# Ordering in the Vector engine's handling of the first two modulation vectors (bias step and finish step)

A Trainium2 kernel in raw Bass, reviewed for correctness before it was run.

## The reference

~~~python
import math
import jax
import jax.numpy as jnp
from jax import lax
import numpy as np
D_MODEL = 1024
BATCH = 1
SEQ = 256
DEPTH = 2
GROUP_WIDTH = D_MODEL // 2
D_MIX = 3 * GROUP_WIDTH
ATTN_HEADS = 4
ATTN_HEAD_DIM = GROUP_WIDTH // (2 * ATTN_HEADS)
Q_BLOCK = 128
SSD_HEAD_DIM = 64
SSD_HEADS = GROUP_WIDTH // SSD_HEAD_DIM
SSD_GROUPS = 2
SSD_STATE = 128
SSD_CONV = 4
SSD_CHUNK = 128
SSD_XBC = GROUP_WIDTH + 2 * SSD_GROUPS * SSD_STATE
SC_WIDTH = GROUP_WIDTH
SC_CONV = 3
D_FF = 2816
N_EXPERTS = 8
TOP_K = 2
D_FF_EXPERT = 3584
MOE_BLOCK = 256
EPS = 1e-6
QK_WIDTH = ATTN_HEADS * 2 * ATTN_HEAD_DIM
IN_WIDTHS = (QK_WIDTH, QK_WIDTH, ATTN_HEADS * 2 * ATTN_HEAD_DIM,
             GROUP_WIDTH, SSD_XBC, SSD_HEADS,
             SC_WIDTH, SC_WIDTH, SC_WIDTH)
IN_COLS = sum(IN_WIDTHS)
IN_SPLITS = tuple(int(v) for v in np.cumsum(IN_WIDTHS)[:-1])
kernel_name = 'hymba_style_diffattn_ssd_shortconv_moe'
def rms_norm(x, g):
    xf = x.astype(jnp.float32)
    y = xf * lax.rsqrt(jnp.mean(xf * xf, axis=-1, keepdims=True) + EPS)
    return (y * g.astype(jnp.float32)).astype(x.dtype)
def gated_group_rmsnorm(y, z, g, groups):
    v = y.astype(jnp.float32) * jax.nn.silu(z.astype(jnp.float32))
    shp = v.shape
    v = v.reshape(shp[:-1] + (groups, shp[-1] // groups))
    v = v * lax.rsqrt(jnp.mean(v * v, axis=-1, keepdims=True) + EPS)
    return v.reshape(shp) * g.astype(jnp.float32)
def causal_depthwise_conv(u, w):
    k, ch = w.shape
    return lax.conv_general_dilated(
        u, w[:, None, :].astype(u.dtype), window_strides=(1,), padding=((k - 1, 0),),
        dimension_numbers=('NWC', 'WIO', 'NWC'), feature_group_count=ch)
def diff_attention(q, k, v, lam):
    b, s, h, _, d = q.shape
    nq = s // Q_BLOCK
    qb = jnp.moveaxis(q.reshape(b, nq, Q_BLOCK, h, 2, d), 1, 0)
    key_pos = jnp.arange(s)
    scale = d ** -0.5
    def block(args):
        q_blk, blk_idx = args
        scores = jnp.einsum('bqhmd,bkhmd->bhmqk', q_blk, k).astype(jnp.float32) * scale
        q_pos = blk_idx * Q_BLOCK + jnp.arange(Q_BLOCK)
        causal = key_pos[None, :] <= q_pos[:, None]
        p = jax.nn.softmax(jnp.where(causal, scores, -jnp.inf), axis=-1)
        p_diff = p[:, :, 0] - lam * p[:, :, 1]
        return jnp.einsum('bhqk,bkhe->bqhe', p_diff.astype(v.dtype), v)
    out = lax.map(block, (qb, jnp.arange(nq)))
    return jnp.moveaxis(out, 0, 1).reshape(b, s, h, 2 * d)
def ssd_chunked_scan(xh, dt, a, bm, cm):
    b, s, h, p = xh.shape
    g, n = bm.shape[2], bm.shape[3]
    r = h // g
    L = SSD_CHUNK
    nc = s // L
    x = xh.reshape(b, nc, L, g, r, p)
    dt = dt.reshape(b, nc, L, g, r)
    bm = bm.reshape(b, nc, L, g, n)
    cm = cm.reshape(b, nc, L, g, n)
    a_cum = jnp.cumsum(dt * a.reshape(g, r), axis=2)
    xdt = x * dt[..., None]
    causal = jnp.tril(jnp.ones((L, L), dtype=bool))[:, :, None, None]
    seg = a_cum[:, :, :, None] - a_cum[:, :, None, :]
    decay = jnp.exp(jnp.where(causal, seg, -jnp.inf))
    cb = jnp.einsum('bclgn,bcsgn->bclsg', cm, bm)
    y_diag = jnp.einsum('bclsgr,bcsgrp->bclgrp', decay * cb[..., None], xdt)
    decay_to_end = jnp.exp(a_cum[:, :, -1:] - a_cum)
    states = jnp.einsum('bclgn,bclgrp->bcgrpn', bm, xdt * decay_to_end[..., None])
    chunk_decay = jnp.exp(a_cum[:, :, -1])
    def step(carry, inp):
        st, dec = inp
        return carry * dec[..., None, None] + st, carry
    init = jnp.zeros((b, g, r, p, n), xh.dtype)
    _, prev = lax.scan(step, init, (jnp.moveaxis(states, 1, 0), jnp.moveaxis(chunk_decay, 1, 0)))
    prev = jnp.moveaxis(prev, 0, 1)
    y_off = jnp.einsum('bclgn,bcgrpn->bclgrp', cm, prev) * jnp.exp(a_cum)[..., None]
    return (y_diag + y_off).reshape(b, s, h, p)
def hybrid_mixer(h, layer_idx, w_in, w_out, lambda_qk, attn_subln, conv_w, conv_b,
                 dt_bias, a_log, d_skip, ssd_norm_g, sconv_w):
    b, s, _ = h.shape
    f32 = jnp.float32
    q, k, v, z, xbc, dt, gate_b, gate_c, u = jnp.split(h @ w_in, IN_SPLITS, axis=-1)
    q = q.reshape(b, s, ATTN_HEADS, 2, ATTN_HEAD_DIM)
    k = k.reshape(b, s, ATTN_HEADS, 2, ATTN_HEAD_DIM)
    v = v.reshape(b, s, ATTN_HEADS, 2 * ATTN_HEAD_DIM)
    lam_init = 0.8 - 0.6 * math.exp(-0.3 * layer_idx)
    lq = lambda_qk.astype(f32)
    lam = jnp.exp(jnp.sum(lq[0] * lq[1])) - jnp.exp(jnp.sum(lq[2] * lq[3])) + lam_init
    attn = diff_attention(q, k, v, lam)
    attn = (rms_norm(attn, attn_subln) * (1.0 - lam_init)).reshape(b, s, GROUP_WIDTH)
    xbc = jax.nn.silu(causal_depthwise_conv(xbc, conv_w) + conv_b)
    xs, bm, cm = jnp.split(xbc, (GROUP_WIDTH, GROUP_WIDTH + SSD_GROUPS * SSD_STATE), axis=-1)
    dt = jax.nn.softplus(dt.astype(f32) + dt_bias.astype(f32))
    a = -jnp.exp(a_log.astype(f32))
    xh = xs.reshape(b, s, SSD_HEADS, SSD_HEAD_DIM).astype(f32)
    ys = ssd_chunked_scan(xh, dt, a,
                          bm.reshape(b, s, SSD_GROUPS, SSD_STATE).astype(f32),
                          cm.reshape(b, s, SSD_GROUPS, SSD_STATE).astype(f32))
    ys = (ys + d_skip.astype(f32)[:, None] * xh).reshape(b, s, GROUP_WIDTH)
    ssd = gated_group_rmsnorm(ys, z, ssd_norm_g, SSD_GROUPS).astype(h.dtype)
    sconv = gate_b * causal_depthwise_conv(gate_c * u, sconv_w)
    return jnp.concatenate([attn, ssd, sconv], axis=-1) @ w_out
def swiglu(h, w1, w3, w2):
    return (jax.nn.silu(h @ w1) * (h @ w3)) @ w2
def moe_swiglu(h, w_router, w1, w3, w2):
    b, s, d = h.shape
    xt = h.reshape(-1, d)
    n = xt.shape[0]
    logits = (xt @ w_router).astype(jnp.float32)
    top_logits, top_idx = lax.top_k(logits, TOP_K)
    gates = jax.nn.softmax(top_logits, axis=-1)
    n_assign = n * TOP_K
    e_flat = top_idx.reshape(-1)
    g_flat = gates.reshape(-1)
    t_flat = jnp.repeat(jnp.arange(n, dtype=jnp.int32), TOP_K)
    order = jnp.argsort(e_flat)
    e_sorted, t_sorted, g_sorted = e_flat[order], t_flat[order], g_flat[order]
    counts = jnp.bincount(e_flat, length=N_EXPERTS)
    padded = (counts + MOE_BLOCK - 1) // MOE_BLOCK * MOE_BLOCK
    start = jnp.cumsum(counts) - counts
    pstart = jnp.cumsum(padded) - padded
    dest = pstart[e_sorted] + jnp.arange(n_assign) - start[e_sorted]
    p_len = -(-n_assign // MOE_BLOCK) * MOE_BLOCK + N_EXPERTS * MOE_BLOCK
    n_blocks = p_len // MOE_BLOCK
    tok_buf = jnp.zeros((p_len,), jnp.int32).at[dest].set(t_sorted)
    gate_buf = jnp.zeros((p_len,), jnp.float32).at[dest].set(g_sorted)
    block_expert = jnp.minimum(
        jnp.searchsorted(jnp.cumsum(padded), jnp.arange(n_blocks) * MOE_BLOCK, side='right'),
        N_EXPERTS - 1)
    xb = xt[tok_buf].reshape(n_blocks, MOE_BLOCK, d)
    def expert_block(args):
        x_blk, e = args
        return swiglu(x_blk, w1[e], w3[e], w2[e])
    yb = lax.map(expert_block, (xb, block_expert)).reshape(p_len, d)
    y = jax.ops.segment_sum(yb * gate_buf[:, None].astype(yb.dtype), tok_buf, num_segments=n)
    return y.reshape(b, s, d)
def setup_inputs(seed: int = 0) -> dict:
    key = jax.random.key(seed)
    ks = jax.random.split(key, 26)
    f32 = jnp.float32
    n_dense = (DEPTH + 1) // 2
    n_moe = DEPTH // 2
    def nrm(i, shape, scale):
        return jax.random.normal(ks[i], shape, f32) * scale
    def gain(i, shape):
        return 1.0 + 0.05 * jax.random.normal(ks[i], shape, f32)
    dt0 = jnp.exp(jax.random.uniform(ks[14], (DEPTH, SSD_HEADS), f32, math.log(1e-3), math.log(1e-1)))
    return {
        'x': nrm(0, (BATCH, SEQ, D_MODEL), 1.0),
        'c': nrm(1, (BATCH, D_MODEL), 1.0),
        'w_mod': nrm(2, (DEPTH, D_MODEL, 6 * D_MODEL), D_MODEL ** -0.5),
        'b_mod': nrm(3, (DEPTH, 6 * D_MODEL), 0.02),
        'norm_mix_pre': gain(4, (DEPTH, D_MODEL)),
        'norm_mix_post': gain(5, (DEPTH, D_MODEL)),
        'norm_ffn_pre': gain(6, (DEPTH, D_MODEL)),
        'norm_ffn_post': gain(7, (DEPTH, D_MODEL)),
        'w_in': nrm(8, (DEPTH, D_MODEL, IN_COLS), D_MODEL ** -0.5),
        'w_out': nrm(9, (DEPTH, D_MIX, D_MODEL), D_MIX ** -0.5),
        'lambda_qk': nrm(10, (DEPTH, 4, ATTN_HEAD_DIM), 0.1),
        'attn_subln': gain(11, (DEPTH, 2 * ATTN_HEAD_DIM)),
        'ssd_conv_w': nrm(12, (DEPTH, SSD_CONV, SSD_XBC), SSD_CONV ** -0.5),
        'ssd_conv_b': nrm(13, (DEPTH, SSD_XBC), 0.02),
        'ssd_dt_bias': dt0 + jnp.log(-jnp.expm1(-dt0)),
        'ssd_a_log': jnp.log(jax.random.uniform(ks[15], (DEPTH, SSD_HEADS), f32, 1.0, 16.0)),
        'ssd_d': gain(16, (DEPTH, SSD_HEADS)),
        'ssd_norm': gain(17, (DEPTH, GROUP_WIDTH)),
        'sconv_w': nrm(18, (DEPTH, SC_CONV, SC_WIDTH), SC_CONV ** -0.5),
        'ffn_w1': nrm(19, (n_dense, D_MODEL, D_FF), D_MODEL ** -0.5),
        'ffn_w3': nrm(20, (n_dense, D_MODEL, D_FF), D_MODEL ** -0.5),
        'ffn_w2': nrm(21, (n_dense, D_FF, D_MODEL), D_FF ** -0.5),
        'moe_router': nrm(22, (n_moe, D_MODEL, N_EXPERTS), D_MODEL ** -0.5),
        'moe_w1': nrm(23, (n_moe, N_EXPERTS, D_MODEL, D_FF_EXPERT), D_MODEL ** -0.5),
        'moe_w3': nrm(24, (n_moe, N_EXPERTS, D_MODEL, D_FF_EXPERT), D_MODEL ** -0.5),
        'moe_w2': nrm(25, (n_moe, N_EXPERTS, D_FF_EXPERT, D_MODEL), D_FF_EXPERT ** -0.5),
    }
def reference(x, c, w_mod, b_mod, norm_mix_pre, norm_mix_post, norm_ffn_pre, norm_ffn_post,
              w_in, w_out, lambda_qk, attn_subln, ssd_conv_w, ssd_conv_b, ssd_dt_bias,
              ssd_a_log, ssd_d, ssd_norm, sconv_w, ffn_w1, ffn_w3, ffn_w2,
              moe_router, moe_w1, moe_w3, moe_w2):
    c_act = jax.nn.silu(c)
    for i in range(DEPTH):
        mod = c_act @ w_mod[i] + b_mod[i]
        shift_m, scale_m, gate_m, shift_f, scale_f, gate_f = [m[:, None, :] for m in jnp.split(mod, 6, axis=-1)]
        h = rms_norm(x, norm_mix_pre[i]) * (1.0 + scale_m) + shift_m
        y = hybrid_mixer(h, i, w_in[i], w_out[i], lambda_qk[i], attn_subln[i],
                         ssd_conv_w[i], ssd_conv_b[i], ssd_dt_bias[i], ssd_a_log[i],
                         ssd_d[i], ssd_norm[i], sconv_w[i])
        x = x + gate_m * rms_norm(y, norm_mix_post[i])
        h = rms_norm(x, norm_ffn_pre[i]) * (1.0 + scale_f) + shift_f
        if i % 2 == 0:
            y = swiglu(h, ffn_w1[i // 2], ffn_w3[i // 2], ffn_w2[i // 2])
        else:
            y = moe_swiglu(h, moe_router[i // 2], moe_w1[i // 2], moe_w3[i // 2], moe_w2[i // 2])
        x = x + gate_f * rms_norm(y, norm_ffn_post[i])
    return x
_drawn_inputs = setup_inputs
def setup_inputs(seed=0):
    import zlib
    import numpy as np
    out = dict(_drawn_inputs(seed))
    spreads = {}
    factors = {'lambda_qk': 2.695,
     'ssd_conv_b': 3.078,
     'ssd_d': 18.791,
     'attn_subln': 3.187,
     'ssd_norm': 2.946}
    for name, (base, spread) in spreads.items():
        noise = np.random.default_rng([zlib.crc32(name.encode()), seed]).standard_normal(out[name].shape)
        drawn = base * np.exp(spread * noise) if base else spread * noise
        out[name] = jnp.asarray(drawn.astype(out[name].dtype))
    for name, factor in factors.items():
        out[name] = (out[name] * factor).astype(out[name].dtype)
    return out
~~~

## The kernel before

This version failed with a data race:

~~~text
RaceCondition: Single-core race (core 0)
READ(modc) without proper synchronization with prior op WRITE(modc) which is DVE instruction #15, but this READ is only synchronized with DVE instructions through #14.
Prior Instruction I-4578 : DVE TensorTensor wait:S[pe_mod_done]>=2 out=[dt.float32@modc_set:[[96, 128], [1, 16]]] in=[dt.float32@ps_set+512:[[4096, 128], [1, 16]], dt.float32@pcol_set+8:[[384, 128], [1, 16]]] op=AluOpType.add 
Current Instruction I-4582 : DVE TensorTensor wait:S[mcol_done]>=4 out=[dt.float32@modc_set:[[96, 128], [1, 16]]] in=[dt.float32@ps_set+1024:[[4096, 128], [1, 16]], dt.float32@modc_set:[[96, 128], [1, 16]]] op=AluOpType.add 
~~~

Parts that the change does not touch are left out, as marked.

~~~python
import math
from contextlib import ExitStack
import concourse.bass as bass
from concourse import mybir
ALU = mybir.AluOpType
ACT = mybir.ActivationFunctionType
AX = mybir.AxisListType
F32 = mybir.dt.float32
F32R = mybir.dt.float32r
I32 = mybir.dt.int32
U32 = mybir.dt.uint32
P = 128
EPS = 1e-6
NEG = -1e30
D = 1024
SEQ = 256
DEPTH = 2
GW = D // 2
HEADS = 4
HD = GW // (2 * HEADS)
SH, SP_, SG, SN = 8, 64, 2, 128
XBC = GW + 2 * SG * SN
SCONV, CCONV = 3, 4
FF = 2816
NE = 8
FE = 3584
KT = D // P
TT = SEQ // P
NM = 6 * KT
OFF = dict(q=0, k=GW, v=2 * GW, z=3 * GW, xbc=4 * GW, dt=4 * GW + XBC)
# ... lines 31 to 33 left out
SLOT = 2048
RING = 6
STAGES = 3
JSTAGES = 6
LEAD = 3
FCH = 512
NCH = FE // FCH
JOB_SLOTS = NCH * 6
EXTRA = 4
COL_RANK = [NE - 1, 0, 0, 3, 4, 5, 6, 1, 2]
COL_BIG, COL_SMALL, COL_LOOP = 1, 3, 7
NCOL = len(COL_RANK) + EXTRA
SMALL = 64
NSMALL = 4
NOTHER = NE - 2 - NSMALL
CLEARED = EXTRA + NSMALL + 1
LOOP_MIN, LOOP_MAX = 1 + NOTHER, 1 + NOTHER + EXTRA
G_SLOTS = (1 + NSMALL) * JOB_SLOTS
NQ = FF // 256
PARTS = 4
NMOD = 6 * PARTS
FIRST_MOD = 2 * PARTS
PE_MODS = {1: (0, 1), 4: (0, 1)}
NORM_DVE, NORM_ACT = (0, 2), (1, 3)
LAST_FIN = [(0, 2), (1, 1)]
OUTS = [("xbc", 0), ("xbc", 1), ("xbc", 2), ("xbc", 3), ("q", 0), ("k", 0), ("v", 0), ("v", 1),
        ("q", 1), ("k", 1), ("gc", 0), ("u", 0), ("gb", 0), ("gc", 1), ("u", 1), ("gb", 1),
        ("z", 0), ("z", 1)]
NOUT = len(OUTS)
TOKEN_MAJOR = ("v", "z")
WOUT_ORDER = [4, 5, 0, 1, 2, 3]
MIX_STEP = [1, 2, 3, 3, 4, 4]
NU = HEADS * TT
BESIDE = {
# ... lines 68 to 80 left out
BEHIND = {
# ... lines 82 to 97 left out
WITHIN = {0: [("ssdn", 0), ("tile", 8)], 1: [("tile", 9)], 2: [("ssdT", 0), ("tile", 10)], 3: [("tile", 11)]}
TILES = {"mix0": [(0, i) for i in range(8, 20)],
         "ffn": [(0, i) for i in range(20, 24)] + [(1, i) for i in range(15)],
         "mix1": [(1, i) for i in range(15, 24)]}
LATE = (0, 4)
SUM_AT = {0: {11: [(2, 0)], 12: [(2, 1)], 14: [(3, 0)], 15: [(3, 1)]},
          1: {7: [(3, 0)], 8: [(3, 1)], 11: [(4, 0)], 12: [(4, 1)], 16: [(5, 0), (5, 1)]}}
LATE_SUM_AT = 4
FINS = {(0, 0): (0, 2), (0, 1): (2, 4), (0, 2): (4, 5), (0, 3): (5, 6),
# ... lines 107 to 123 left out
GROUP = group()
AT = {slot: g for g, slot in enumerate(GROUP)}
LAST_C = NSMALL * NCH - 1
# ... lines 127 to 141 left out
PLACES_C = 22
CS, BS = range(NSMALL * NCH), range(NCH)
GROUP_PE = steps_at(*[(AT["S", "w3", c, 1], ("sT1", c)) for c in CS], *[(s_at(c), ("sT3", c)) for c in CS], *[(s_at(NCH * j - 1), ("rows", j)) for j in range(1, NSMALL)],
# ... lines 145 to 147 left out
GROUP_ACT = steps_at((2, ("y0", 0)),
# ... lines 149 to 155 left out
GROUP_DVE = steps_at(*[(AT["S", "w3", c, 1] + lag(c), ("add", c)) for c in CS],
# ... lines 157 to 264 left out
RMS = ["pre_mix", "ssd", "attn", "post_mix", "pre_ffn", "post_ffn"]
WIDE = ["pre_mix", "post_mix", "pre_ffn", "post_ffn"]
RMS_OF = dict(pre_mix=D, ssd=GW // SG, attn=2 * HD, post_mix=D, pre_ffn=D, post_ffn=D)
def lam_init(layer):
    return 0.8 - 0.6 * math.exp(-0.3 * layer)
def build(nc, x, c, w_mod, b_mod, norm_mix_pre, norm_mix_post, norm_ffn_pre, norm_ffn_post,
# ... lines 271 to 282 left out
    SCHED = schedule()
# ... lines 284 to 289 left out
    ND = len(staged_src)
# ... lines 291 to 302 left out
    NS = len(stream)
    used_by = {n: k + 1 for k, n in enumerate(stream_of)}
    assert len(stream_of) == ND and all(n in used_by for n in range(NS - RING, NS))
    JOB = []
# ... lines 307 to 322 left out
    with ExitStack() as ctx:
        def sb(name, shape, dt=F32, stack=ctx):
            return stack.enter_context(nc.sbuf_tensor(name, shape, dt))
        def sem(name):
            return ctx.enter_context(nc.semaphore(name))
# ... lines 328 to 384 left out
        PADX = CCONV - 1
        PADU = SCONV - 1
# ... lines 387 to 469 left out
        h_rows = nc.dram_tensor("tokens", (SEQ, D), F32, kind="Internal").ap()
        y_rows = nc.dram_tensor("moe_rows", ((NCOL + 1) * P, D), F32, kind="Internal").ap()
        ps = ctx.enter_context(nc.psum_tensor("ps", [P, 8, 512], F32))
# ... lines 473 to 484 left out
        FIN_AT = {fin: n + 1 for n, fin in enumerate((l, i) for name, l, i in SCHED if name == "modfin")}
        PEB = 1
        SSDB = 3
        DTC, ACC, ALC, CBC = 0, 16, 32, 256
# ... lines 489 to 492 left out
        LGB, RB = 2, 3
        UPB, GATEB, TPB, YB = 0, 1, 2, 4
        XB, IDXB = [3, 6], 7
        SUP, SGATE = 6, 7
# ... lines 497 to 500 left out
        PART = SLOT // 2
# ... lines 502 to 508 left out
        GN, GD = NS + JOB_SLOTS, ND + JOB_SLOTS
# ... lines 510 to 638 left out
        ROW_BMOD = 8
        GAIN = {"pre_mix": 0, "post_mix": 16, "pre_ffn": 32, "post_ffn": 48}
        ROW_CW = 64
        ROW_CB, ROW_SW, ROW_SN, ROW_AS = 0, 16, 40, 48
        DT_BIAS, A_LOG, D_SKIP = range(3)
        NOUT_Z = OUTS.index(("z", 1)) + 1
        NOUT_V = OUTS.index(("v", 1)) + 1
        NOUT_GB = OUTS.index(("gb", 1)) + 1
# ... lines 647 to 1035 left out
                split(3)
                if not first:
                    act.wait_ge(st_used, ahead(job) + (ND + 1))
                    act.wait_ge(y_free, job + 1)
                    nc.scalar.copy(y_e[:], pair(YB)).then_inc(ye_out, 1)
                silu(0)
                for ch in range(1, NCH + 1):
                    o = 4 if ch == 1 else 6 * ch - 2
                    split(o)
                    split(o + 1)
                    if first and ch == NCH - 1:
                        gathered_small(1, SGATE)
                        gathered_big(2, xb_hi)
                    if ch < NCH:
                        split(o + 2)
                        split(o + 3)
                        silu(ch)
                        transposed(ch - 1)
                        split(o + 4)
                        split(o + 5)
                    else:
                        transposed(ch - 1)
                        if first:
                            gathered_big(4, xe_hi)
                        else:
                            gathered_hi(job + 1)
            expert(0, True)
            act.wait_ge(routed, 1)
            n_jobs = act.value_load(njob[0:1, 0:1], min_val=LOOP_MIN, max_val=LOOP_MAX)
            for g in range(G_SLOTS):
                n = GN + g
                act.wait_ge(landed[n % RING], 16 * (n // RING + 1))
                act.wait_ge(st_used, GD + g - JSTAGES + 1)
                for part in map(columns, range(2)):
                    nc.scalar.copy(jst_hi[g % JSTAGES][:, part], ring[:, n % RING, part]).then_inc(hi_ready, 1)
                for step, c in GROUP_ACT.get(g, ()):
                    if step == "y0":
                        act.wait_ge(st_used, GD)
                        act.wait_ge(y_free, 1)
                        nc.scalar.copy(y_e[:], pair(YB)).then_inc(ye_out, 1)
                    elif step == "s1":
                        act.wait_ge(st_used, GD + AT["S", "w1", c, 1] + 1)
                        if c:
                            act.wait_ge(s_t1, c)
                        nc.scalar.copy(s_up, ps[:, SUP, :]).then_inc(s_out, 1)
                    elif step == "s3":
                        act.wait_ge(st_used, GD + AT["S", "w3", c, 1] + 1)
                        if c:
                            act.wait_ge(s_tp, c)
                        nc.scalar.copy(s_gate, ps[:, SGATE, :]).then_inc(s_out, 1)
                    elif step == "silu":
                        act.wait_ge(s_ad, c + 1)
                        nc.scalar.activation(s_silu, s_silu, ACT.Silu).then_inc(s_sl, 1)
                    elif step == "hi":
                        act.wait_ge(s_ac, c + 1)
                        if c:
                            act.wait_ge(st_used, GD + AT["S", "w2", c - 1, 1] + 1)
                        nc.scalar.copy(sa[:, :, 0:SMALL], s_act.rearrange("p (k n) -> p k n", n=SMALL)).then_inc(s_th, 1)
                    elif step == "rows":
                        gathered_small(5 + c, SUP)
                    elif step == "raw":
                        act.wait_ge(st_used, GD + sum_at(c) + 1)
                        if c:
                            act.wait_ge(ssum_done, c)
                        nc.scalar.copy(s_raw, pair(YB)).then_inc(sraw_ready, 1)
                    elif step == "sum":
                        act.wait_ge(ssum_done, c + 1)
                        if c:
                            act.wait_ge(s_free, c)
                        nc.scalar.copy(s_sum[0:SMALL, :], pair(YB)[0:SMALL, :]).then_inc(ssum_out, 1)
                    elif step == "bsilu":
                        act.wait_ge(st_used, GD + AT["B", "w1", c, 1] + 1)
                        if c:
                            act.wait_ge(b_tp, TT * c)
                        for t in range(TT):
                            nc.scalar.activation(m_act[:, t, :], ps[:, t, :], ACT.Silu).then_inc(b_sl, 1)
                    elif step == "bhi":
                        if c:
                            act.wait_ge(st_used, GD + AT["B", "w2", c - 1, 1] + 1)
                        for t in range(TT):
                            act.wait_ge(b_tp, TT * c + t + 1)
                            nc.scalar.copy(a_hi[:, t], ps[:, t, :].rearrange("p (k n) -> p k n", k=4)).then_inc(b_th, 1)
                    elif step == "next":
                        gathered_hi(1, [SGATE, SUP])
            with act.Fori(1, n_jobs) as job:
                expert(job, False)
            act.wait_ge(y_free, n_jobs + 1)
            act.wait_ge(st_used, n_jobs * JOB_SLOTS + (G_SLOTS + ND))
            nc.scalar.copy(y_e[:, 0:512], ps[:, YB, :]).then_inc(ye_half, 1)
            act.wait_ge(sT_done, 1)
            nc.scalar.copy(selT[:].rearrange("p t n -> p (t n)"), ps[:, IDXB, 0:TT * P]).then_inc(sT_ready, 1)
            for t in range(TT):
                act.wait_ge(ysub_done, t + 1)
                square_block(DEPTH - 1, "post_ffn", t, y_moe[:, t, :], y_back[:, :, 0, :])
        @block.vector
        def _(dve):
            nc.vector.memset(praw[:], 0.0).then_inc(zeroed, 1)
            def per_head(a):
                return a.unsqueeze(2).to_broadcast([P, SH, SP_])
            def heads(a):
                return a.rearrange("p (h n) -> p h n", h=SH)
            def raw(a):
                return a.bitcast(F32)
            def norm(l, s):
                n = 2 * l + s
                for m, g in enumerate(NORM_DVE):
                    dve.wait_ge(xnT_ready, 4 * n + g + 1)
                    for j in range(2):
                        kt = 2 * g + j
                        nc.vector.tensor_scalar(hT[:, kt, :], ps[:, norm_bank(l, s, g), j * SEQ:(j + 1) * SEQ],
                                                acol[:, l, s, kt:kt + 1], modc[:, l, 3 * KT * s + kt:3 * KT * s + kt + 1],
                                                ALU.mult, ALU.add)
                    nc.vector.drain().then_inc(hT_ready, 1)
                if (l, s) == (1, 1):
                    return
                for g in range(4):
                    k = slice(2 * g, 2 * g + 2)
                    dve.wait_ge(hh_ready, 4 * n + g + 1)
                    nc.vector.tensor_tensor(h_lo[:, k, :], hT[:, k, :], raw(h_hi[:, k, :]), ALU.subtract).then_inc(hl_ready, 1)
            def normalised(l, s):
                name = ("pre_mix", "pre_ffn")[s]
                r = rq(l, name)
                for t in range(TT):
                    dve.wait_ge(xr_ready, block_of(l, name, t))
                    half = slice(0, D // 2)
                    nc.vector.tensor_scalar(xn[:, t, half], x_tok[:, t, half], rstd[:, r, t:t + 1], None, ALU.mult)
                    nc.vector.drain().then_inc(xn_ready, 1)
            def gated(t, part, gate):
                nc.vector.tensor_tensor(xn[:, t, :], part, gate[:], ALU.mult)
                nc.vector.drain()
            def added(l, name, t):
                dve.wait_ge(xr_ready, block_of(l, name, t))
                nc.vector.scalar_tensor_tensor(out=x_tok[:, t, :], in0=xn[:, t, :], scalar=rstd[:, rq(l, name), t:t + 1],
                                               in1=x_tok[:, t, :], op0=ALU.mult, op1=ALU.add)
                nc.vector.drain().then_inc(x_ready, 1)
            def post_norm(l, s):
                name = ("post_mix", "post_ffn")[s]
                dve.wait_ge(grow_ready, 2 * l + s + 1)
                for t in range(TT):
                    dve.wait_ge(xs_ready, block_of(l, name, t))
                    gated(t, pair(4 * s + 2 * t), gate_ffn if s else gate_row)
                    added(l, name, t)
            n_split = n_macc = 0
            dve.wait_ge(c_ready, 1)
            for name, l, i in SCHED:
                if name == "split":
                    n, k = stream_of[n_split], n_split
                    dve.wait_ge(hi_ready, k + 1)
                    if k >= STAGES:
                        dve.wait_ge(st_used, k - STAGES + 1)
                    nc.vector.tensor_tensor(ring_lo[:, n % RING, :], ring[:, n % RING, :], raw(st_hi[k % STAGES][:]),
                                            ALU.subtract).then_inc(lo_ready, 1)
                    n_split += 1
                elif name == "mod":
                    n = stream_of_mod[n_macc]
                    vector = 6 * l + i // PARTS
                    dve.wait_ge(landed[n % RING], 16 * (n // RING + 1))
                    if i % PARTS == 0 and vector >= 2:
                        dve.wait_ge(mcol_done, 2 * (vector - 1))
                    w = ring[:, n % RING, :].rearrange("p (k n) -> p k n", k=KT // PARTS)
                    acc = macc[vector % 2][:]
                    for k in dve_rows(l, i):
                        kt = KT // PARTS * (i % PARTS) + k
                        if k != dve_rows(l, i)[0] or not starts(l, i):
                            nc.vector.drain()
                            nc.vector.scalar_tensor_tensor(out=acc, in0=w[:, k, :], scalar=c_act[:, kt:kt + 1], in1=acc,
                                                           op0=ALU.mult, op1=ALU.add)
                        else:
                            nc.vector.tensor_scalar(acc, w[:, k, :], c_act[:, kt:kt + 1], None, ALU.mult)
                    nc.vector.drain().then_inc(macc_ready, 1)
                    n_macc += 1
                elif name == "modfin":
                    first, end = FINS[l, i]
                    a, b = KT * first, KT * end
                    dve.wait_ge(mcol_done, 12 * l + 2 * end)
                    bias = modc[:, 0, a:b] if (l, i) == (0, 0) else cols(0, ROW_BMOD + NM * l + a, b - a)
                    nc.vector.tensor_tensor(modc[:, l, a:b], ps[:, mod_bank(l, first), a:b], bias, ALU.add)
                    nc.vector.drain()
                    for s, (pre, post) in enumerate((("pre_mix", "post_mix"), ("pre_ffn", "post_ffn"))):
                        o = 3 * KT * s
                        if a <= o + KT < b:
                            nc.vector.scalar_tensor_tensor(out=acol[:, l, s], in0=modc[:, l, o + KT:o + 2 * KT], scalar=1.0,
                                                           in1=cols(1, GAIN[pre] + KT * l, KT), op0=ALU.add, op1=ALU.mult)
                        if a <= o + 2 * KT < b:
                            nc.vector.tensor_tensor(gcol[:, l, s], modc[:, l, o + 2 * KT:o + 3 * KT],
                                                    cols(1, GAIN[post] + KT * l, KT), ALU.mult)
                    nc.vector.drain().then_inc(mod_ready, 1)
                elif name == "xn":
                    if l or i:
                        normalised(l, i)
                elif name == "norm":
                    norm(l, i)
                elif name == "params":
                    dve.wait_ge(parT, 1)
                    nc.vector.tensor_copy(pcol[:], ps[:, SSDB, 0:3 * P])
                    nc.vector.drain().then_inc(pars, 1)
                elif name == "pebias":
                    dve.wait_ge(pe_mod_done, len(PE_MODS))
                    nc.vector.tensor_tensor(modc[:, 0, 0:2 * KT], ps[:, PEB, 0:2 * KT],
                                            cols(0, ROW_BMOD, 2 * KT), ALU.add)
                elif name == "lam":
                    nc.vector.tensor_tensor(lamp[:], lamq[:, :, 0::2, :], lamq[:, :, 1::2, :], ALU.mult)
                    nc.vector.drain()
                    nc.vector.tensor_reduce(lams[:], lamp[:], AX.X, ALU.add).then_inc(lam_s, 1)
                    dve.wait_ge(lam_e, 1)
                    nc.vector.tensor_tensor(nlam[:], lame[:, :, 1], lame[:, :, 0], ALU.subtract)
                    nc.vector.drain()
                    for ll in range(DEPTH):
                        nc.vector.tensor_scalar(nlam[:, ll:ll + 1], nlam[:, ll:ll + 1], -lam_init(ll), None, ALU.add)
                        nc.vector.tensor_scalar(subc[:, ll:ll + 1], col(2, ROW_AS + ll), 1.0 - lam_init(ll), None, ALU.mult)
                    nc.vector.drain()
                elif name == "conv":
                    dve.wait_ge(proj_out, NOUT * l + i + 1)
                    if i == 0:
                        nc.vector.memset(xbcT[:, :, 0:PADX], 0.0)
                        nc.vector.drain()
                    if 4 * l + i > 0:
                        dve.wait_ge(conv_done, 4 * l + i)
                    for k in range(CCONV):
                        for j in range(2):
                            ct = 2 * i + j
                            w = col(1, ROW_CW + 8 * CCONV * l + 8 * k + ct)
                            if k == 0:
                                nc.vector.tensor_scalar(cacc[:, j, :], xbcT[:, ct, 0:SEQ], w,
                                                        col(2, ROW_CB + 8 * l + ct), ALU.mult, ALU.add)
                            else:
                                nc.vector.scalar_tensor_tensor(out=cacc[:, j, :], in0=xbcT[:, ct, k:k + SEQ], scalar=w,
                                                               in1=cacc[:, j, :], op0=ALU.mult, op1=ALU.add)
                        last = nc.vector.drain()
                    last.then_inc(conv_acc, 1)
                elif name == "dt_sp":
                    dve.wait_ge(dt_mm, l + 1)
                    bias = small[:, DT_BIAS, SH * l:SH * (l + 1)].unsqueeze(1).to_broadcast([P, TT, SH])
                    nc.vector.tensor_tensor(dtr[:], ps[:, SSDB, DTC:DTC + TT * SH].rearrange("p (t h) -> p t h", t=TT),
                                            bias, ALU.add)
                    nc.vector.drain()
                    nc.vector.scalar_tensor_tensor(out=dta[:], in0=dtr[:], scalar=-1.0, in1=dtr[:], op0=ALU.mult, op1=ALU.min)
                    nc.vector.drain().then_inc(dt_a, 1)
                    nc.vector.tensor_scalar(dtr[:], dtr[:], 0.0, None, ALU.max)
                    dve.wait_ge(dt_e, 2 * l + 1)
                    nc.vector.tensor_scalar(dtu[:], dte_[:], 1.0, None, ALU.add)
                    nc.vector.drain().then_inc(dt_a, 1)
                    nc.vector.tensor_scalar(dtv[:], dtu[:], -1.0, None, ALU.add)
                    nc.vector.drain()
                    nc.vector.tensor_scalar(dtz[:], dtv[:], 0.0, None, ALU.is_equal)
                    nc.vector.drain()
                    nc.vector.tensor_tensor(dtv[:], dtv[:], dtz[:], ALU.add)
                    nc.vector.drain()
                    nc.vector.reciprocal(dtv[:], dtv[:])
                    nc.vector.tensor_tensor(dtz[:], dtz[:], dte_[:], ALU.mult)
                    nc.vector.drain()
                    nc.vector.tensor_tensor(dtv[:], dtv[:], dte_[:], ALU.mult)
                    nc.vector.tensor_tensor(dtr[:], dtr[:], dtz[:], ALU.add)
                    dve.wait_ge(dt_e, 2 * l + 2)
                    nc.vector.drain()
                    nc.vector.tensor_tensor(dtv[:], dtv[:], dtl[:], ALU.mult)
                    nc.vector.drain()
                    nc.vector.tensor_tensor(dtr[:], dtr[:], dtv[:], ALU.add)
                    nc.vector.drain()
                    an = aexp[:, SH * l:SH * (l + 1)].unsqueeze(1).to_broadcast([P, TT, SH])
                    nc.vector.scalar_tensor_tensor(out=dA[:], in0=dtr[:], scalar=-1.0, in1=an, op0=ALU.mult, op1=ALU.mult)
                    nc.vector.drain().then_inc(dt_ready, 1)
                elif name == "cum_sub":
                    dve.wait_ge(cum_done, l + 1)
                    nc.vector.tensor_copy(acum[:], ps[:, SSDB, ACC:ACC + TT * SH].rearrange("p (t h) -> p t h", t=TT))
                    nc.vector.drain()
                    nc.vector.tensor_scalar(nacum[:], acum[:], -1.0, None, ALU.mult)
                    nc.vector.tensor_tensor(dsub[:], ps[:, SSDB, ALC:ALC + SH], acum[:, 0, :], ALU.subtract)
                    nc.vector.drain().then_inc(cum_sub, 1)
                elif name == "tok_out":
                    dve.wait_ge(tok_done, l + 1)
                    dskip = per_head(small[:, D_SKIP, SH * l:SH * (l + 1)])
                    for t in range(TT):
                        nc.vector.tensor_tensor(heads(xdt[:, t, :]), heads(ps[:, 4 + t, :]), per_head(dtr[:, t, :]), ALU.mult)
                        nc.vector.tensor_tensor(heads(ytok[:, t, :]), heads(ps[:, 4 + t, :]), dskip, ALU.mult)
                    nc.vector.drain()
                    dve.wait_ge(cum_exp, l + 1)
                    nc.vector.tensor_tensor(heads(xdte[:]), heads(xdt[:, 0, :]), per_head(dend[:]), ALU.mult)
                    nc.vector.drain().then_inc(xdt_ready, 1)
                elif name == "dec_cb":
                    dve.wait_ge(dec_ready, 2 * l + i + 1)
                    for g in range(SG):
                        cb = ps[:, SSDB, CBC + g * P:CBC + (g + 1) * P].unsqueeze(1).to_broadcast([P, 4, P])
                        nc.vector.tensor_tensor(decay[:, 4 * g:4 * g + 4, :], decay[:, 4 * g:4 * g + 4, :], cb, ALU.mult)
                    nc.vector.drain().then_inc(mt_ready, 1)
                elif name == "y":
                    dve.wait_ge(y_done, 2 * l + i + 1)
                    nc.vector.tensor_tensor(ytok[:, i, :], ps[:, 4, :], ytok[:, i, :], ALU.add)
                    if i == 0:
                        pass
                    else:
                        nc.vector.tensor_tensor(heads(xdt[:, 0, :]), heads(ps[:, 5, :]), per_head(eacum[:]), ALU.mult)
                        nc.vector.drain()
                        nc.vector.tensor_tensor(ytok[:, 1, :], ytok[:, 1, :], xdt[:, 0, :], ALU.add)
                    nc.vector.drain().then_inc(y_out, 1)
                elif name == "zy":
                    dve.wait_ge(proj_out, NOUT * l + NOUT_Z)
                    nc.vector.tensor_tensor(ytok, ytok, sz[:], ALU.mult)
                    nc.vector.drain().then_inc(v_ready, 1)
                elif name == "ssdn":
                    r = rq(l, "ssd")
                    dve.wait_ge(rstd_ready, 2 * l + 2)
                    for t in range(TT):
                        rs = rstd[:, r, t * SG:(t + 1) * SG].unsqueeze(2).to_broadcast([P, SG, 256])
                        yv = ytok[:, t, :].rearrange("p (g n) -> p g n", g=SG)
                        nc.vector.tensor_tensor(yv, yv, rs, ALU.mult)
                    nc.vector.drain().then_inc(vn_ready, 1)
                elif name == "sconv":
                    two = slice(2 * i, 2 * i + 2)
                    dve.wait_ge(proj_out, NOUT * l + OUTS.index(("gb", i)) + 1)
                    nc.vector.memset(uT[:, two, 0:PADU], 0.0)
                    nc.vector.tensor_tensor(uT[:, two, PADU:], uT[:, two, PADU:], gcT[:, two, :], ALU.mult)
                    nc.vector.drain()
                    for k in range(SCONV):
                        for j in (2 * i, 2 * i + 1):
                            w = col(2, ROW_SW + 12 * l + 4 * k + j)
                            if k == 0:
                                nc.vector.tensor_scalar(gcT[:, j, :], uT[:, j, 0:SEQ], w, None, ALU.mult)
                            else:
                                nc.vector.scalar_tensor_tensor(out=gcT[:, j, :], in0=uT[:, j, k:k + SEQ], scalar=w,
                                                               in1=gcT[:, j, :], op0=ALU.mult, op1=ALU.add)
                        nc.vector.drain()
                    nc.vector.tensor_tensor(gbT[:, two, :], gcT[:, two, :], gbT[:, two, :], ALU.mult)
                    nc.vector.drain().then_inc(sconv_ready, 1)
                elif name == "sconv_split":
                    two = slice(2 * i, 2 * i + 2)
                    dve.wait_ge(mixh_ready, 6 * l + i + 1)
                    nc.vector.tensor_tensor(sc_lo[:, two, :], gbT[:, two, :], raw(sc_hi[:, two, :]),
                                            ALU.subtract).then_inc(mixl_ready, 1)
                elif name == "sc":
                    t = i % TT
                    n = P * (t + 1)
                    b = i % 2
                    dve.wait_ge(sc_done, NU * l + i + 1)
                    if NU * l + i >= 2:
                        dve.wait_ge(e_ready, NU * l + i - 1)
                    sc = ps[:, 6, :].rearrange("p (m n) -> p m n", m=2)[:, :, 0:n]
                    mk = maskq[:].rearrange("p a n -> p (a n)")[:, SEQ - n:SEQ].unsqueeze(1).to_broadcast([P, 2, n])
                    nc.vector.scalar_tensor_tensor(out=s_sb[:, b, :, 0:n], in0=sc, scalar=-HD ** -0.5, in1=mk,
                                                   op0=ALU.mult, op1=ALU.add)
                    nc.vector.drain()
                    nc.vector.tensor_reduce(nb[:, b], s_sb[:, b, :, 0:n], AX.X, ALU.min)
                    nc.vector.drain().then_inc(sm_ready, 1)
                elif name == "pd":
                    n = P * (i % TT + 1)
                    b = i % 2
                    dve.wait_ge(e_ready, NU * l + i + 1)
                    if NU * l + i >= 2:
                        dve.wait_ge(pt_done, NU * l + i - 1)
                        dve.wait_ge(pv_out, NU * l + i - 1)
                    nc.vector.reciprocal(er[:, b], es[:, b])
                    nc.vector.drain()
                    nc.vector.scalar_tensor_tensor(out=lr[:, b:b + 1], in0=es[:, b, 0:1], scalar=nlam[:, l:l + 1],
                                                   in1=er[:, b, 1:2], op0=ALU.mult, op1=ALU.mult)
                    nc.vector.drain()
                    nc.vector.scalar_tensor_tensor(out=pd[:, b, 0:n], in0=e_sb[:, b, 1, 0:n], scalar=lr[:, b:b + 1],
                                                   in1=e_sb[:, b, 0, 0:n], op0=ALU.mult, op1=ALU.add)
                    nc.vector.drain().then_inc(pd_ready, 1)
                elif name == "attnorm":
                    r = rq(l, "attn")
                    dve.wait_ge(rstd_ready, 2 * l + 1)
                    for t in range(TT):
                        rs = rstd[:, r, t * HEADS:(t + 1) * HEADS].unsqueeze(2).to_broadcast([P, HEADS, P])
                        ov = o_tok[:, t, :].rearrange("p (h n) -> p h n", h=HEADS)
                        nc.vector.tensor_tensor(ov, ov, rs, ALU.mult)
                    nc.vector.drain().then_inc(on_ready, 1)
                elif name == "attmix":
                    for t in range(TT):
                        dve.wait_ge(mixh_ready, 6 * l + 3 + t)
                        last = nc.vector.scalar_tensor_tensor(out=att_lo[:, :, t * P:(t + 1) * P],
                                                              in0=ps[:, 6 + t, :].rearrange("p (h n) -> p h n", h=HEADS),
                                                              scalar=subc[:, l:l + 1], in1=raw(att_hi[:, :, t * P:(t + 1) * P]),
                                                              op0=ALU.mult, op1=ALU.subtract)
                    last.then_inc(mixl_ready, 1)
                elif name == "ssdT":
                    for j in range(4):
                        if j % 2 == 0:
                            dve.wait_ge(mixh_ready, 6 * l + 5 + j // 2)
                        last = nc.vector.scalar_tensor_tensor(out=h_lo[:, 4 + j, :], in0=pair(4)[:, j * SEQ:(j + 1) * SEQ],
                                                              scalar=col(2, ROW_SN + 4 * l + j), in1=raw(h_hi[:, 4 + j, :]),
                                                              op0=ALU.mult, op1=ALU.subtract)
                    last.then_inc(mixl_ready, 1)
                elif name == "gate":
                    dve.wait_ge(f_sl, i + 1)
                    dve.wait_ge(st_used, through("gate", l, i))
                    if i:
                        dve.wait_ge(f_h, i)
                        nc.vector.drain()
                    nc.vector.tensor_tensor(f_act[:], f_silu[:], ps[:, 1, :].rearrange("p (j n) -> p j n", j=2),
                                            ALU.mult).then_inc(f_ac, 1)
                    dve.wait_ge(f_h, i + 1)
                    nc.vector.tensor_tensor(f_lo[:, i % 2], f_act[:], raw(f_hi[:, i % 2]), ALU.subtract).then_inc(f_l, 1)
                elif name == "post":
                    if (l, i) == (0, 1):
                        dve.wait_ge(rows_cleared, 16 * CLEARED)
                    post_norm(l, i)
            def split_of(job, i):
                n = NS + i
                for part, count in zip(map(columns, range(2)), parts_of(i, job)):
                    dve.wait_ge(hi_ready, count)
                    nc.vector.tensor_tensor(ring_lo[:, n % RING, part], ring[:, n % RING, part],
# ... lines 1437 to 2239 left out
_INS = ["x", "c", "w_mod", "b_mod", "norm_mix_pre", "norm_mix_post", "norm_ffn_pre", "norm_ffn_post",
# ... lines 2241 to 2243 left out
_OUTS = [((1, SEQ, D), "float32")]
def kernel(**inputs):
# ... lines 2246 to 2251 left out
    for name in _INS:
        a = _np.ascontiguousarray(inputs[name])
        arrays[f"in_{name}_dram"] = a
        args.append(nc.dram_tensor(f"in_{name}_dram", a.shape, _mybir.dt.from_np(a.dtype), kind="ExternalInput").ap())
    for i, (shape, dtype) in enumerate(_OUTS):
        dt = _mybir.dt.from_np(_np.dtype(dtype))
        args.append(nc.dram_tensor(f"out_{i}_dram", shape, dt, kind="ExternalOutput").ap())
# ... lines 2259 to 2262 left out
~~~

## The change

Part of the first layer's modulation product runs on TensorE, the rest on VectorE. `pebias` adds the `b_mod` columns to the TensorE partial sum in PSUM bank `PEB` and leaves the result in `modc`. `modfin (0, 0)` then uses that `modc` slice as the bias for the VectorE partial sum. The change orders the two VectorE steps through the engine's drain, as the neighbouring steps already are.

~~~diff
--- before.py
+++ after.py
@@ -1232,8 +1232,9 @@
                 elif name == "pebias":
                     dve.wait_ge(pe_mod_done, len(PE_MODS))
                     nc.vector.tensor_tensor(modc[:, 0, 0:2 * KT], ps[:, PEB, 0:2 * KT],
                                             cols(0, ROW_BMOD, 2 * KT), ALU.add)
+                    nc.vector.drain()
                 elif name == "lam":
                     nc.vector.tensor_tensor(lamp[:], lamq[:, :, 0::2, :], lamq[:, :, 1::2, :], ALU.mult)
                     nc.vector.drain()
                     nc.vector.tensor_reduce(lams[:], lamp[:], AX.X, ALU.add).then_inc(lam_s, 1)
~~~

## The check

The check is the build for the chip, then a run in the instruction-level simulator with its race detector on. The run must end, and the outputs must be finite and agree with the reference within bounds. The ways it can end:

A. it passes
B. a data race: two accesses to the same memory (SBUF, PSUM or DRAM) that nothing orders, a PSUM bank conflict among them
C. a semaphore race: a wait that different increments can meet, or an increment or clear that is not ordered with a wait and can change what the wait sees
D. deadlock or hang: instructions wait on each other for ever, whether the build finds the cycle, the simulator stops, or the run times out
E. NaN or inf turns up in an output or on the way
F. wrong values: finite, but they differ from the reference by more than the check allows
G. a read of memory that was never written or still holds another tile's data, or an access out of bounds
H. the build refuses the kernel: no space, an operand or instruction that the hardware rules do not allow, or a check of the builder such as low-precision accumulation
I. the chip stops the program with an error

## The review, before the run

**The reported hazard.** `pebias` writes `modc[:, 0, 0:2 * KT]`, columns 0 to 15. `FINS[0, 0] = (0, 2)` gives `a, b = 0, 16`. `bias = modc[:, 0, a:b]` is therefore a read of exactly those columns, and the same instruction rewrites them.

The wait in between, `dve.wait_ge(mcol_done, 12 * l + 2 * end)`, is `>= 4` here. It concerns PE work on bank 2 and says nothing about the `pebias` write. VectorE program order alone does not make a read-after-write safe, as the Trainium skill's "VectorE: DVE Perf Modes" states.

**Does the drain close it?** The trace counts compute instructions and not drains. One `praw` memset, twelve modulation rows and one `params` copy make 14, so `pebias` is #15. The twelve are six parts of two rows, because `PE_MODS` takes both rows of parts 1 and 4.

"Synchronized through #14" therefore means through the last drain before `pebias`. The new `nc.vector.drain()` raises that to #15 before the finishing add, #17. An explicit drain waits until the engine is idle, as the Trainium skill's "PSUM — Partial Sum Buffer" says. The read-after-write and the write-after-write on `modc` are both covered.

**After the finish.** `modfin` drains between its add and the `acol`/`gcol` reads of `modc`. It then publishes with `nc.vector.drain().then_inc(mod_ready, 1)`. The visible readers of `modc` on VectorE, in `norm`, come after that. The new drain carries no increment, so no semaphore count moves. It waits on no other engine, so it adds no cycle.

**Inputs of `pebias`.** PSUM bank 1 is complete when `pe_mod_done >= len(PE_MODS)`, which is 2, and the trace shows that value. `pcol` is written in `params`, which ends in a drain. `ROW_BMOD + NM * DEPTH = 8 + 96 = 104` fits in 128 columns. Each add takes one PSUM operand and one SBUF operand, which is legal.

**Reuse of bank 1.** `pebias` raises no semaphore, so a later PE write to bank 1 must be ordered through something after it.
- Projections need `hT`. VectorE produces groups 0 and 2 after `modfin`, and the `hT_ready` increments sit on drains.
- Transposes for `norm (0, 0)` need no modulation, so they could overwrite the TensorE partial sum if `norm_bank(0, 0, g)` contained bank 1. That function is not shown. Banks 1, 2 and 3 are in use at the start (`PEB`, the traced `mod_bank`, `SSDB`), and the function takes `l`, which suggests that the first norm is placed elsewhere.

**Ring slots of parts 1 and 4.** With no VectorE rows, these parts are read from their slots by PE alone. The refill must wait for PE, and that wait is not shown. If these parts open the stream, `RING = 6` puts part 7 into part 1's slot. That refill lands before `modfin (0, 0)`, and the previous run reached that point without a report on it.

**Values.** `modfin` computes PE part + `b_mod` + VectorE part, so each row is counted once and the bias once. `starts` must make part 5 the initialiser of `macc[1]`, because part 4 has no VectorE rows; it is not shown.

PE's accumulation order in bank 1 matters too. A start flag clears the written-bits of the whole bank, so a column's two rows must finish before another column's start. Otherwise, on the chip, the first row is lost and the values come out wrong. The two PE parts use separate column ranges, so part 4's start does no harm to finished part 1 data.

**Other VectorE steps.** In `lam`, `conv`, `dt_sp`, `cum_sub`, `y`, `sconv`, `sc` and `pd`, each visible dependent pair has a drain between. In `gate`, the chain `f_ac` → `f_h` orders the read of `f_act`, and a drain precedes its next write.

**Least trusted place.** The unseen PE half of this split: its accumulation order, its ring release and the banks of the first transposes. The previous run stopped at VectorE instruction 17, so nothing later has been exercised with this split in place.

Chances: A 0.71, B 0.12, C 0.02, D 0.03, E 0.02, F 0.07, G 0.02, H 0.01, I 0.00.

Forecast: A.

## The result

The version passed the check. It also gave the right result on a Trainium2 chip.

## Why

**The pair that failed before.** `pebias` writes `modc[:, 0, 0:2 * KT]`, which is columns 0 to 15. `modfin (0, 0)` takes `first, end = 0, 2`, so `a, b = 0, 16`, and its `bias` is `modc[:, 0, a:b]`. The finishing add reads those 16 columns and writes them again. The trace shows this: `modc_set:[[96, 128], [1, 16]]` is the output of the earlier instruction, and both an input and the output of the later one.

The wait that `modfin` places before its add is `dve.wait_ge(mcol_done, 12 * l + 2 * end)`, which is 4 here. The trace prints it as `S[mcol_done]>=4`, and the race was still reported. That wait guards the partial sum in bank 2 (`ps_set+1024`, at 512 words a bank). It says nothing about VectorE's own write.

**What now orders it.** `nc.vector.drain()` stands directly after the `pebias` add, so the engine is idle before the finishing add starts. The Trainium skill's "VectorE: DVE Perf Modes" says that the pipeline flush after every operation does not make a same-engine read-after-write safe. The remedies it reports are a semaphore, one intervening VectorE operation or strict ordering; it does not list an explicit drain among them. The earlier run and this one differ by that one line, and they decide it: without the line the detector stops, with it the check passes.

**The place of the drain matters.** A drain before the `pebias` add would have covered only instructions up to #14, which the report already counted as synchronised. That variant was not run.

**The chain after the add.** `modfin` drains between its add and the `acol` product. For `(0, 0)` the test `a <= o + KT < b` is 0 <= 8 < 16, so `acol[:, 0, 0]` reads columns 8 to 15 just written. Without that second drain the same kind of race would be there (not run). The last drain carries `then_inc(mod_ready, 1)`, so `mod_ready` rises only after both results have landed. The other `modfin` steps take their bias from `cols(0, ROW_BMOD + ...)`, so none of them reads a `modc` slice that it is about to replace.

**Counts.** The new drain has no `then_inc`, so no semaphore value changes. It waits for no other engine, so it cannot close a cycle.

**Inputs of `pebias`.** Bank 1 (`ps_set+512`) is read after `pe_mod_done >= 2`, the length of `PE_MODS`. `pcol` is written under `params`, which ends in `nc.vector.drain().then_inc(pars, 1)`. Each add has one PSUM and one SBUF tensor input, within the limit of one PSUM tensor input for a VectorE instruction.

**Values.** The result is the TensorE part plus `b_mod`, plus the VectorE part. The bias enters once, because `(0, 0)` is the only finish that takes `modc` in place of the `b_mod` columns. A `modfin` that added `cols(...)` for `(0, 0)` too would have lost the TensorE rows and given wrong values (not run).

**Not settled by the lines.** The accumulation order of the TensorE rows in bank 1, the release of the ring slots of parts 1 and 4, and the bank of the first norm's transposes are not visible. The pass shows that no fault surfaced there in this run, but not which line protects each.

That #15 is made up of one memset, twelve rows and one copy before it is a reading of the constants. The report gives only the numbers.

## On a chip

The skill page "VectorE: DVE Perf Modes" reports stale same-engine reads measured on trn2, so a simulator pass alone leaves open whether the explicit drain is enough on silicon; the stated right result on a Trainium2 chip agrees with it for this kernel, though a right result alone does not prove which line did the ordering. Nothing shown says how many chip runs were made, or with which inputs.

## The review in hindsight

The review forecast A, and it passed. The deciding step was reading `FINS[0, 0]` as `a, b = 0, 16` and seeing that the finishing add reads exactly the columns `pebias` wrote, while the `mcol_done` wait concerns another engine. It then checked that the drain comes after the write, carries no increment, and is followed by a drained chain to `mod_ready`.

One argument was weaker than it looked: "the previous run reached that point without a report on it". Where a run stops on its first race, silence about other buffers is only partial evidence. The count of fourteen earlier instructions was likewise stated as fact, although it assumes how the tool numbers instructions and that no other VectorE work comes earlier. Neither point carried the forecast, and the remaining doubt was placed on TensorE's side of the split, where no fault showed.

## What to carry to other kernels

When a VectorE step starts to read what an earlier VectorE step wrote, look for an explicit drain or a completion wait after the writer; program order does not order the two, and a wait on another engine's semaphore does so only if that increment itself follows the writer's completion. Compute the real column ranges on both sides, since an in-place add whose bias is the same slice hides the dependence behind a variable. For a repair of a reported race, check that the ordering step comes after the named writer and before the named reader, that any semaphore count it changes still fits the waits on it, and that later readers of the same buffer are ordered as well.
